# A change to a kernel

A Trainium2 kernel in Tile. Each change is traced through the code before it is run; then its result is given, and at the end why.

## The inputs

From the reference program:

~~~python
D_MODEL = 1024
BATCH = 1
SEQ = 1024
DEPTH = 2
CHUNK = 64
POOL_WINDOWS = (2, 4, 8, 16)
POOL_GROUPS = len(POOL_WINDOWS)
D_POOL = D_MODEL // 2
POOL_GW = D_POOL // POOL_GROUPS
D_CONV = D_MODEL // 2
CONV_WIDTH = 31
D_IN_EVEN = D_POOL + 2 * D_CONV
D_MIX_EVEN = D_POOL + D_CONV
SGU_LEN = 2 * CHUNK
SGU_HEADS = 4
D_SGU = D_MODEL
SGU_HD = D_SGU // SGU_HEADS
D_FF = 2816
FFN_CONV_WIDTH = 3
N_EVEN = (DEPTH + 1) // 2
N_ODD = DEPTH // 2
EPS = 1e-6
kernel_name = "pool_conformer_sgu_convffn_hybrid"
_first_inputs = setup_inputs
~~~

The reference program's inputs, by name, type and shape:

~~~text
x: float32 [1, 1024, 1024]
ev_w_in: float32 [1, 1024, 1536]
ev_pool_w: float32 [1, 4, 128, 128]
ev_pool_scale: float32 [1, 512]
ev_conv_w: float32 [1, 31, 512]
ev_conv_b: float32 [1, 512]
ev_cn_g: float32 [1, 512]
ev_cn_b: float32 [1, 512]
ev_w_out: float32 [1, 1024, 1024]
od_w_in: float32 [1, 1024, 2048]
od_vn_g: float32 [1, 1024]
od_vn_b: float32 [1, 1024]
od_w_s: float32 [1, 4, 128, 128]
od_b_s: float32 [1, 4, 128]
od_w_out: float32 [1, 1024, 1024]
ffn_w_up: float32 [2, 1024, 5632]
ffn_conv_w: float32 [2, 3, 5632]
ffn_conv_b: float32 [2, 5632]
ffn_w_down: float32 [2, 2816, 1024]
mix_norm_g: float32 [2, 1024]
ffn_norm_g: float32 [2, 1024]
final_norm_g: float32 [1024]
~~~

## The kernel

This version passes the check below. Parts that the changes do not touch are left out, as marked.

~~~python
from contextlib import ExitStack, contextmanager, nullcontext
import numpy as np
import concourse.bass as bass
import concourse.tile as tile
from concourse import mybir
from concourse._compat import with_exitstack
from concourse.masks import make_identity
F32 = mybir.dt.float32
F32R = mybir.dt.float32r
BF16 = mybir.dt.bfloat16
AF = mybir.ActivationFunctionType
ALU = mybir.AluOpType
PSUM = bass.MemoryType.PSUM
P = 128
D = 1024
S = 1024
HS = S // 2
KT = D // P
DP = 512
WINDOWS = (2, 4, 8, 16)
CW = 31
DFF = 2816
NF = DFF // P
NB = 2
PAD = 32
NSIDE = (9, 6, 8, 12)
BUFS = {"wr": 2, "wh": 4}
FFN_BUFS = {"hl": 4, "raw": 2, "z": 3}
LEAD = 6
LN0 = (36, 10, 4)
LN1 = (8, 10, 5)
WARM = 9
N0LAG = (20, 33)
NORM_LAG = ((8, 10), (6, 5))
EPS = 1e-6
COLS = {}
_n = 0
for _name, _w in (
    ("mix_g", 2 * KT),
    ("ffn_g", 2 * KT),
    ("fin_g", KT),
# ... lines 42 to 47 left out
    ("vn_b", KT),
    ("fconv_w", 2 * 3 * 2 * NF),
    ("fconv_b", 2 * 2 * NF),
):
    COLS[_name] = _n
    _n += _w
NCOLS = _n
@with_exitstack
def trunk_kernel(ctx: ExitStack, tc: tile.TileContext, a: dict, out: bass.AP):
    nc = tc.nc
    xT, cols_d = a["xT"], a["cols"]
    const = ctx.enter_context(tc.tile_pool(name="const", bufs=1))
    xpool = ctx.enter_context(tc.tile_pool(name="xpool", bufs=1))
    actp = ctx.enter_context(tc.tile_pool(name="actp", bufs=28))
    npool = ctx.enter_context(tc.tile_pool(name="npool", bufs=2))
    tiny = ctx.enter_context(tc.tile_pool(name="tiny", bufs=2))
    weights = {t: ctx.enter_context(tc.tile_pool(name=t, bufs=n)) for t, n in BUFS.items()}
    now = {"turn": {}}
    @contextmanager
    def stage(name, psum):
        with (
            tc.tile_pool(name=name, bufs=1, reuse_waits="tile") as mp,
            tc.tile_pool(name=f"ps_{name}", bufs=psum, space=PSUM, reuse_waits="tile") as pp,
        ):
            now.update(mp=mp, pp=pp)
            yield mp
    def buf(tag, shape, dtype, name):
        return weights[tag].tile(shape, dtype, tag=tag, name=name)
    def ffn_buf(tag, dtype, name, own=None):
        if own is None and tag != "z":
            own = now["turn"][tag] = not now["turn"].get(tag, False)
        if own is False:
            return buf({"raw": "wr", "hl": "wh"}[tag], [P, 2, HS], dtype, name)
        return now["mp"].tile([P, 2, HS], dtype, tag=tag, name=name, bufs=FFN_BUFS[tag])
    def sooner(n):
        return tc.high_priority(offset=n)
    def ps(name):
        return now["pp"].tile([P, HS], F32, tag="pp", name=name)
    def ps2(name):
        return [ps(f"{name}_{h}") for h in range(2)]
    def width(h):
        return HS if h < 2 else HS // 2
    def half(h):
        lo = h * HS if h < 2 else HS + (h - 2) * HS // 2
        return slice(lo, lo + width(h))
    pend = []
    def later(n, fn):
        pend.append([n, fn])
    def tick(n=1):
        for p in pend:
            p[0] -= n
        while True:
            due = [p for p in pend if p[0] <= 0]
            if not due:
                return
            pend.remove(due[0])
            due[0][1]()
    zero = const.tile([P, HS], BF16, name="zero")
    nc.vector.memset(zero, 0.0)
    ident = const.tile([P, P], F32, name="ident")
    make_identity(nc, ident)
    ones = const.tile([P, 1], F32, name="ones")
    nc.vector.memset(ones, 1.0)
    mean_c = const.tile([P, 1], F32, name="mean_c")
    nc.vector.memset(mean_c, 1.0 / DP)
    mhalf = const.tile([P, 4], F32, name="mhalf")
    nc.vector.memset(mhalf, -0.5)
    inv_cnt = const.tile([P, 16], F32, name="inv_cnt")
    for t in range(16):
        nc.gpsimd.memset(inv_cnt[:, t : t + 1], 1.0 / (t + 1))
    table = const.tile([P, 1], F32, name="table")
    nc.scalar.activation(table, ones, AF.Sigmoid)
    g0 = const.tile([P, KT], F32, name="g0")
    nc.scalar.dma_start(g0, cols_d[:, COLS["mix_g"] : COLS["mix_g"] + KT])
    cols = const.tile([P, NCOLS], F32, name="cols")
    def col(name, i):
        c = COLS[name] + i
        return cols[:, c : c + 1]
    def split(src, H, L, leng=None):
        made = nc.scalar.copy(H, src)
        (leng or nc.gpsimd).tensor_tensor(L, src, H.bitcast(F32), op=ALU.subtract)
        return made
    def load_split(src_ap, shape, name, leng=None):
        raw = buf("wr", shape, F32, f"r_{name}")
        nc.sync.dma_start(raw, src_ap)
        H, L = [buf("wh", shape, F32R, f"{i}_{name}") for i in "HL"]
        split(raw, H, L, leng)
        return H, L
    def wtile(w_d, name, leng=None):
        return load_split(w_d, [P, KT, P], name, leng=leng)
    def mm3(outs, wH, wL, xs, first, last):
        for o, (xH, xL) in zip(outs, xs):
            nc.tensor.matmul(o, wH, xH, start=first, stop=False)
            nc.tensor.matmul(o, wH, xL, start=False, stop=False)
        for o, (xH, xL) in zip(outs, xs):
            nc.tensor.matmul(o, wL, xH, start=False, stop=last)
        tick(sum(o.shape[-1] for o in outs) / HS)
    def gemm_half(o, W, act, h, ks=range(KT)):
        for k in ks:
            mm3([o], W[0][:, k], W[1][:, k], [act[k][h]], k == 0, k == KT - 1)
    def gemm(W, act, name):
        pt = ps2(f"p_{name}")
        for k in range(KT):
            mm3(pt, W[0][:, k], W[1][:, k], act[k], k == 0, k == KT - 1)
        return pt
    def gemm_pair(Ws, act, name):
        pts = [[None, None] for _ in range(2)]
        for h in range(2):
            for i in range(2):
                pts[i][h] = ps(f"p_{name}{i}_{h}")
                gemm_half(pts[i][h], Ws[i], act, h)
        return pts
    def token_sums(st, srcs):
        for tb in range(srcs[0].shape[-1] // P):
            for i, s in enumerate(srcs):
                nc.tensor.matmul(
                    st[:, tb : tb + 1],
                    s[:, tb * P : (tb + 1) * P],
                    ones,
                    start=i == 0,
                    stop=i == len(srcs) - 1,
                )
    def rstd(st, n, scale, name):
        v = tiny.tile([P, n], F32, tag="v", name=f"v_{name}")
        nc.vector.tensor_scalar(v, st[:, :n], scale, EPS, op0=ALU.mult, op1=ALU.add)
        r = tiny.tile([P, n], F32, tag="r", name=f"r_{name}")
        nc.gpsimd.tensor_tensor(r, v, mhalf[:, :n], op=ALU.pow)
        return r
    def bcast(r, name):
        st = ps(f"bc_{name}")
        n = r.shape[-1]
        for tb in range(n):
            nc.tensor.matmul(
                st[:, tb * P : (tb + 1) * P],
                r[:, tb : tb + 1].broadcast_to([P, P]),
                ident,
                start=True,
                stop=True,
            )
        return st[:, : n * P]
    x = [xpool.tile([P, S], F32, name=f"x{k}") for k in range(KT)]
    class Norm:
        def __init__(self, gname, goff, name, pool=npool, tags=("acc", "sq")):
            self.g, self.off, self.name, self.pool, self.tags = gname, goff, name, pool, tags
            self.acc = [{} for _ in range(4)]
        def feed(self, k, h, eng=nc.vector):
            n = f"{self.name}{k}{h}"
            acc = self.acc[h]
            sq = self.pool.tile([P, width(h)], F32, tag=self.tags[eng in acc], name=f"sq_{n}", bufs=2)
            nc.scalar.activation(sq, x[k][:, half(h)], AF.Square)
            if eng in acc:
                eng.tensor_tensor(acc[eng], acc[eng], sq, op=ALU.add)
            else:
                acc[eng] = sq
        def apply(self, h, fn, d0, d1):
            n = f"{self.name}{h}"
            def stats():
                st = ps(f"st_{n}")
                token_sums(st, list(self.acc[h].values()))
                with sooner(300):
                    r = rstd(st, width(h) // P, 1.0 / D, n)
                later(d1, lambda: fn(h, bcast(r, n)))
            later(d0, stats)
        def to(self, act, pace):
            def fn(h, rb):
                def one(k):
                    hf = npool.tile([P, HS], F32, tag="hf", name=f"hf_{self.name}{k}{h}", bufs=3)
                    nc.vector.scalar_tensor_tensor(
                        hf, x[k][:, half(h)], col(self.g, self.off + k), rb, op0=ALU.mult, op1=ALU.mult
                    )
                    H, L = act_half(act, k, h)
                    split(hf, H, L, nc.vector if k % 2 == 0 else nc.gpsimd)
                for k in range(KT):
                    later(pace[h] * k, lambda k=k: one(k))
            return fn
    def new_act(n):
        return [[None, None] for _ in range(n)]
    def act_half(act, k, h):
        t = actp.tile([P, 2, HS], F32R, tag="act", name=f"act{k}{h}")
        act[k][h] = [t[:, i] for i in range(2)]
        return act[k][h]
    def out_proj(w_d, act, nxt, fin, name, order=range(KT)):
        for h in range(2):
            for m in range(KT):
                W = wtile(w_d[m], f"{name}{m}_{h}")
                o = ps(f"po_{name}{h}{m}")
                for i, k in enumerate(order):
                    mm3([o], W[0][:, k], W[1][:, k], [act[k][h]], i == 0, i == KT - 1)
                nc.vector.tensor_tensor(x[m][:, half(h)], o, x[m][:, half(h)], op=ALU.add)
                nxt.feed(m, h)
            nxt.apply(h, fin, *NORM_LAG[h])
    def put_set(sets, p, src, leng):
        t = actp.tile([P, 2, HS], F32R, tag="act", name="set")
        nc.scalar.copy(t[:, 0], src)
        leng.tensor_tensor(t[:, 1], src, t[:, 0].bitcast(F32), op=ALU.subtract)
        sets[p].append((t[:, 0], t[:, 1]))
    def new_sets():
        return {p: [] for p in range(1, 8)}
    def hf_tile(name):
        return npool.tile([P, HS], F32, tag="hf", name=name, bufs=3)
    def matmul3(o, H, L, xH, xL, first, last):
        nc.tensor.matmul(o, H, xH, start=first, stop=False, skip_group_check=True)
        nc.tensor.matmul(o, H, xL, start=False, stop=False, skip_group_check=True)
        nc.tensor.matmul(o, L, xH, start=False, stop=last, skip_group_check=True)
    def bank(tag, name):
        return now["pq"].tile([P, HS], F32, tag=tag, name=name)
    class Quad:
        def __init__(self, name, load, sets, evict):
            self.name, self.sets, self.evict = name, sets, evict
            self.load, self.a, self.sums = load, None, None
        def blocks(self, own=None):
            if self.a is None:
                self.a = self.load(own)
            return self.a
        def parts(self, src, name, own=None):
            t = ffn_buf("hl", F32R, f"w{name}_{self.name}", own)
            H, L = [t[:, i].rearrange("p (k c) -> p k c", c=P) for i in range(2)]
            nc.scalar.copy(H, src)
            nc.gpsimd.tensor_tensor(L, src, H.bitcast(F32), op=ALU.subtract)
            return H, L
        def operand(self, p):
            a11, a12, a21, a22 = self.blocks()
            if p == 5:
                s = ffn_buf("hl", F32, f"S_{self.name}")
                self.sums = [s[:, i].rearrange("p (k c) -> p k c", c=P) for i in range(2)]
                s1, s2 = self.sums
                nc.gpsimd.tensor_tensor(s1, a21, a22, op=ALU.add)
                nc.gpsimd.tensor_tensor(s2, s1, a11, op=ALU.subtract)
            if p == 7:
                s3, s4 = self.sums
                nc.gpsimd.tensor_tensor(s3, a11, a21, op=ALU.subtract)
                nc.gpsimd.tensor_tensor(s4, a12, s4, op=ALU.subtract)
            src = {1: a11, 2: a12, 4: a22}[p] if p in (1, 2, 4) else self.sums[{5: 0, 6: 1, 7: 0, 3: 1}[p]]
            return self.parts(src, p)
        def product(self, W, B, o, start):
            for k in range(4):
                matmul3(o, W[0][:, k], W[1][:, k], *B[k], start and k == 0, k == 3)
                tick()
        def copy_on(self, tag, src):
            o = bank(tag, f"{tag}_{self.name}")
            if (tag, now["primed"].get(tag, 0)) in (("qb", 0), ("qb", 1), ("qe", 0), ("qe", 1)):
                now["primed"][tag] = now["primed"].get(tag, 0) + 1
                nc.tensor.matmul(o, zero[:, :P], zero, start=True, stop=True)
            nc.scalar.copy(o, src)
            return o
        def step(self, p):
            W, B = self.operand(p), self.sets[p]
            if p == 1:
                self.qa = bank("qa", f"qa_{self.name}")
                self.product(W, B, self.qa, True)
                self.qb = self.copy_on("qb", self.qa)
            elif p == 5:
                self.qe = bank("qe", f"qe_{self.name}")
                self.product(W, B, self.qe, True)
                self.s5 = hf_tile(f"s5_{self.name}")
                nc.scalar.copy(self.s5, self.qe)
            elif p == 6:
                self.product(W, B, self.qb, False)
                nc.vector.tensor_tensor(self.qe, self.qb, self.s5, op=ALU.add)
            elif p == 2:
                self.product(W, B, self.qa, False)
                self.evict(0, 0, self.qa)
            elif p == 7:
                self.product(W, B, self.qb, False)
                c22 = ps(f"c22_{self.name}")
                nc.vector.tensor_tensor(c22, self.qb, self.s5, op=ALU.add)
                self.evict(1, 1, c22)
            elif p == 3:
                self.product(W, B, self.qe, False)
                self.evict(0, 1, self.qe)
            else:
                self.product(W, B, self.qb, False)
                self.evict(1, 0, self.qb)
        def ready(self, own):
            with sooner(1000 if own else 0):
                a = self.blocks(own)
                self.W = {i: self.parts(a[i], f"e{i}", own) for i in (0, 2, 1, 3)}
        def early(self):
            W, o = self.W, [None, None]
            self.on = [None, None]
            for part in range(2):
                o[part] = bank("qa", f"qa_{self.name}")
                self.product(W[2 * part], self.sets[1], o[part], True)
                with sooner(200):
                    self.on[part] = self.copy_on(("qb", "qe")[part], o[part])
            for part in range(2):
                self.product(W[2 * part + 1], self.sets[2], o[part], False)
                with sooner(200):
                    self.evict(part, 0, o[part])
        def late(self):
            for part in range(2):
                for i, p in enumerate((5, 3)):
                    self.product(self.W[2 * part + i], self.sets[p], self.on[part], False)
                with sooner(200):
                    self.evict(part, 1, self.on[part])
    def run_quads(quads, n_early):
        for i, q in enumerate(quads[:n_early]):
            q.ready(i == 0)
        for q in quads[:n_early]:
            q.early()
        for q in quads[:n_early]:
            q.late()
        n = len(quads)
        order = [(n_early, 1), (n_early, 5)]
        for i in range(n_early, n):
            order += [(i, 6), (i, 2), (i + 1, 1), (i, 7), (i, 3), (i + 1, 5), (i, 4)]
        for i, p in order:
            if i < n:
                quads[i].step(p)
    def first_sets(nxt, sets):
        b0, b1 = [], []
        n = nxt.name
        def minus(eng, o, one, two):
            eng.tensor_tensor(o, one, two, op=ALU.subtract)
        def others(k):
            last = k == 3
            b12, b22 = b1[k][:, 0], b1[k][:, 1]
            t1, b21 = b0[k][:, 0], b0[k][:, 1]
            minus(nc.vector, t1, b22, t1)
            put_set(sets, 6, t1, nc.vector)
            t4 = hf_tile(f"t4_{n}") if last else b21
            minus(nc.gpsimd, t4, b21, t1)
            put_set(sets, 4, t4, nc.gpsimd)
            t3 = hf_tile(f"t3_{n}") if last else b12
            minus(nc.gpsimd, t3, b22, b12)
            put_set(sets, 7, t3, nc.vector)
        def fn(h, rb):
            def norm(k, o):
                nc.vector.scalar_tensor_tensor(
                    o, x[k][:, half(h)], col(nxt.g, nxt.off + k), rb, op0=ALU.mult, op1=ALU.mult
                )
            for k in range(4):
                b = actp.tile([P, 2, HS], F32, tag="act", name=f"b{h}_{n}{k}")
                (b1 if h else b0).append(b)
                for i in range(2):
                    norm(k + 4 * i, b[:, i])
                if h == 0:
                    for i in range(2):
                        put_set(sets, 1 + i, b[:, i], (nc.vector, nc.gpsimd)[i])
                else:
                    put_set(sets, 3, b[:, 1], nc.gpsimd)
                    t1 = b0[k][:, 0]
                    minus(nc.vector, t1, b[:, 0], t1)
                    put_set(sets, 5, t1, nc.vector)
                    later(14 + 6 * k, lambda k=k: others(k))
        return fn
    NP = NF // 2
    EARLY = 2
    def up(layer, sets, hid_d):
        stores = []
        def load(j):
            def fn(own=None):
                raws = []
                for part in range(2):
                    r = ffn_buf("raw", F32, f"r_u{layer}_{part}_{j}", own)
                    r = r.rearrange("p i (k c) -> p (i k) c", c=P)
                    nc.sync.dma_start(r, a["w_up"][layer, part * NF + j])
                    raws.append(r)
                return raws[0][:, :4], raws[0][:, 4:], raws[1][:, :4], raws[1][:, 4:]
            return fn
        def evict(j):
            z, edge, done, kept = [None, None], [None, None], [], []
            def new_z(part):
                if part == 1 and j == EARLY - 1:
                    return [
                        npool.tile([P, HS], F32, tag="sq", name=f"z{part}{h}_{layer}_{j}", bufs=2) for h in range(2)
                    ]
                t = ffn_buf("z", F32, f"z{part}_{layer}_{j}")
                return [t[:, h] for h in range(2)] + [t]
            def fn(part, h, src):
                f = part * NF + j
                w = [col("fconv_w", (layer * 3 + i) * 2 * NF + f) for i in range(3)]
                b = col("fconv_b", layer * 2 * NF + f)
                if z[part] is None:
                    z[part] = new_z(part)
                o = z[part][h]
                nc.scalar.activation(o, src, AF.Identity, bias=b, scale=w[2])
                for s in (1, 2):
                    nc.vector.scalar_tensor_tensor(
                        o[:, s:], src[:, : HS - s], w[2 - s], o[:, s:], op0=ALU.mult, op1=ALU.add
                    )
                done.append((part, h))
                if h == 0:
                    edge[part] = src[:, HS - 2 :]
                    if (part, 1) not in done:
                        if not kept:
                            kept.append(tiny.tile([P, 2, 2], F32, tag="edge", name=f"edge{layer}_{j}", bufs=3))
                        e = kept[0][:, part]
                        nc.scalar.copy(e, edge[part])
                        edge[part] = e
                if (part, 0) in done and (part, 1) in done:
                    o, e = z[part][1], edge[part]
                    for i, c, t in ((0, 1, 1), (0, 0, 0), (1, 1, 0)):
                        oc = o[:, i : i + 1]
                        nc.scalar.activation(oc, e[:, c : c + 1], AF.Identity, bias=oc, scale=w[t])
                if len(done) == 4:
                    for h in range(2):
                        sg = ps(f"sg{layer}_{j}{h}")
                        nc.scalar.activation(sg, z[1][h], AF.Sigmoid)
                        nc.vector.tensor_tensor(sg, z[1][h], sg, op=ALU.mult)
                        nc.vector.tensor_tensor(z[0][h], z[0][h], sg, op=ALU.mult)
                    if j < NF - 2:
                        nc.sync.dma_start(hid_d[j], z[0][2])
                    else:
                        stores.append(lambda: nc.sync.dma_start(hid_d[j], z[0][2]))
            return fn
        run_quads([Quad(f"u{layer}_{j}", load(j), sets, evict(j)) for j in range(NF)], EARLY)
        return stores
    def down(layer, hid_d, nxt, fin, stores):
        A, B = [[None] * 4 for _ in range(2)]
        hid, two_raw, s2 = {}, {}, {}
        s3_d = [tc.dram_tile([P, HS], F32, name=f"s3_{layer}_{i}") for i in range(NP)]
        def hidden(i):
            if i not in hid:
                b = []
                for f in (2 * i, 2 * i + 1):
                    t = actp.tile([P, 2, HS], F32, tag="act", name=f"hid{layer}_{f}")
                    nc.sync.dma_start(t, hid_d[f])
                    b += [t[:, 1], t[:, 0]]
                hid[i] = b
            return hid[i]
        def raw(tag, srcs, name):
            t = ffn_buf(tag, F32, f"d{name}_{layer}")
            for k, src in enumerate(srcs):
                made = nc.sync.dma_start(t[:, k], src)
            return t, made
        def block(r, c, i):
            return a["w_down"][layer, r, c, i]
        def tt(eng, o, one, two, op=ALU.subtract):
            eng.tensor_tensor(o, one, two, op=op)
        def operand_w(p, i):
            if p in (1, 2, 4, 7):
                if i % 2 == 0:
                    ii = range(i, min(i + 2, NP))
                    srcs = [s3_d[k] if p == 7 else block(*{1: (0, 0), 2: (0, 1), 4: (1, 1)}[p], k) for k in ii]
                    two_raw[p], made = raw("raw", srcs, f"{p}_{i}")
                    if stores and i == 2:
                        with tc.issue_after(made.ins):
                            while stores:
                                stores.pop(0)()
                src = two_raw[p][:, i % 2]
            elif p == 5:
                t, _ = raw("raw", [block(1, 0, i), block(1, 1, i)], f"5_{i}")
                src = t[:, 0]
                tt(nc.gpsimd, src, src, t[:, 1], ALU.add)
            elif p == 6:
                t, _ = raw("raw", [block(0, 0, i), block(1, 0, i)], f"6_{i}")
                z, _ = raw("z", [block(1, 1, i), block(0, 1, i)], f"3_{i}")
                s3, src = t[:, 0], t[:, 1]
                tt(nc.gpsimd, s3, s3, src)
                nc.sync.dma_start(s3_d[i], s3)
                tt(nc.vector, src, z[:, 0], s3)
                s2[i] = z[:, 1], src
            else:
                src, s2_i = s2.pop(i)
                tt(nc.gpsimd, src, src, s2_i)
            t = ffn_buf("hl", F32R, f"w{p}_{layer}_{i}")
            nc.scalar.copy(t[:, 0], src)
            tt(nc.gpsimd, t[:, 1], src, t[:, 0].bitcast(F32))
            return t[:, 0], t[:, 1]
        def operand(p, i):
            b11, b12, b21, b22 = hidden(i)
            if p == 5:
                tt(nc.vector, b11, b12, b11)
            elif p == 6:
                tt(nc.vector, b11, b22, b11)
            elif p == 7:
                tt(nc.vector, b12, b22, b12)
            src = {1: b11, 5: b11, 6: b11, 3: b22, 7: b12, 2: b21, 4: b21}[p]
            s = {p: []}
            put_set(s, p, src, nc.vector)
            if p == 2:
                tt(nc.vector, b21, b21, b11)
            return s[p][0]
        def product(q, O, W, X, first, last):
            c = slice(q * P, (q + 1) * P)
            matmul3(O[q], W[0][:, c], W[1][:, c], *X, first, last)
            tick()
        def step(p, i):
            O, first = {1: (A, True), 6: (A, False), 7: (A, False), 5: (B, True), 3: (B, False), 2: (B, True)}[p]
            first = first and i == 0
            W, X = operand_w(p, i), operand(p, i)
            for q in range(4):
                if first:
                    tag = (("qa", "qa", "qb", "qb"), ("qe", "qe", "pp", "pp"))[O is B][q]
                    O[q] = ps(f"p{p}_{layer}_{q}") if tag == "pp" else bank(tag, f"p{p}_{layer}_{q}")
                product(q, O, W, X, first, i == NP - 1)
        def take(O, q, part, h, final=False):
            m = 2 * q + part
            xs = x[m][:, half(h)]
            with sooner(100):
                nc.vector.tensor_tensor(xs, O[q], xs, op=ALU.add)
                if final:
                    nxt.feed(m, h)
        def takes(O, part, h, final=False):
            for q in range(4):
                take(O, q, part, h, final)
        def two(p, r, after_p, after_r):
            for i in range(NP + 2):
                if i < NP:
                    step(p, i)
                    if i == NP - 1:
                        after_p()
                if i >= 2:
                    step(r, i - 2)
            after_r()
        def x12():
            takes(A, 0, 0)
        two(1, 5, lambda: takes(A, 0, 1), lambda: takes(B, 1, 0))
        two(6, 3, x12, lambda: takes(B, 0, 0, True))
        for i in range(NP):
            step(7, i)
        takes(A, 1, 0, True)
        for i in range(NP):
            step(2, i)
        takes(B, 0, 1, True)
        nxt.apply(0, fin, 5, 8)
        tail = NP - 3
        ops = []
        for i in range(NP):
            ops.append((operand_w(4, i), operand(4, i)))
            if i < tail:
                for q in range(4):
                    product(q, A, *ops[i], False, False)
        for q in range(4):
            for i in range(tail, NP):
                product(q, A, *ops[i], False, i == NP - 1)
            take(A, q, 1, 1, True)
        nxt.apply(1, fin, *NORM_LAG[1])
    def ffn(layer, sets, nxt, fin):
        hid_d = [tc.dram_tile([P, 2, HS], F32, name=f"hid{layer}_{j}") for j in range(NF)]
        with (
            tc.tile_pool(name=f"pq{layer}", bufs=2, space=PSUM, reuse_waits="tile") as pq,
            stage(f"ffn{layer}", 2),
        ):
            now.update(pq=pq, primed={})
            stores = up(layer, sets, hid_d)
            down(layer, hid_d, nxt, fin, stores)
            while pend and layer == NB - 1:
                tick()
    with stage("mix0", 8) as mp:
        pw = mp.tile([P, 4, P], F32, name="pw")
        gl = [mp.tile([P, PAD + S], F32, name=f"gl{c}") for c in range(4)]
        for c in range(4):
            nc.gpsimd.memset(gl[c][:, :PAD], 0.0)
        y = [[None, None] for _ in range(4)]
        def conv(c, h, acc):
            def src(k):
                o = PAD + h * HS - (CW - 1 - k)
                return gl[c][:, o : o + HS]
            def w(k):
                return col("conv_w", c * CW + k)
            n = f"{c}{h}"
            nc.scalar.activation(acc, src(CW - 1), AF.Identity, bias=col("conv_b", c), scale=w(CW - 1))
            side = None
            for k in range(NSIDE[c]):
                pr = mp.tile([P, HS], F32, tag="pr" if k else "side", name=f"pr{n}_{k}", bufs=2)
                nc.scalar.activation(pr, src(k), AF.Copy, scale=w(k))
                if side is None:
                    side = pr
                else:
                    nc.gpsimd.tensor_tensor(side, side, pr, op=ALU.add)
            for k in range(CW - 2, NSIDE[c] - 1, -1):
                yield nc.vector.scalar_tensor_tensor(acc, src(k), w(k), acc, op0=ALU.mult, op1=ALU.add)
            if h == 0:
                y[c][0] = mp.tile([P, HS], F32, tag="y", name=f"y{c}0", bufs=4)
            else:
                y[c][1] = gl[c][:, PAD + HS :]
            nc.vector.tensor_tensor(y[c][h], acc, side, op=ALU.add)
        def convs(a_, b_, lead=0):
            runs = [conv(*i, ps("pc%d%d" % i)) for i in (a_, b_)]
            for step in range(lead):
                ins = next(runs[0])
            with tc.issue_after(ins.ins) if lead else nullcontext():
                while runs:
                    runs = [r for r in runs if next(r, None) is not None]
        n0 = [Norm("mix_g", 0, "n0"), Norm("mix_g", 0, "n0", mp, ("side", "pr"))]
        h0 = new_act(KT)
        rb = [mp.tile([P, HS], F32, tag="y", name=f"rb{h}", bufs=4) for h in range(2)]
        warm = ps("warm")
        for i in range(WARM):
            nc.tensor.matmul(warm[:, :P], ident, ident, start=True, stop=True)
        first = []
        for h in range(2):
            src = a["ev_in"][4 + 4 * h]
            raw = buf("wr", [P, KT, P], F32, f"r_first{h}")
            W = [buf("wh", [P, KT, P], F32R, f"{i}_first{h}") for i in "HL"]
            first.append(W)
            step = 4 if h else 2
            for lo in range(0, KT, step):
                ks = slice(lo, lo + step)
                nc.sync.dma_start(raw[:, ks], src[:, ks])
                last_split = split(raw[:, ks], W[0][:, ks], W[1][:, ks], nc.vector)
                if not h:
                    for k in range(lo, lo + step):
                        nc.sync.dma_start(x[k][:, half(0)], xT[k * P : (k + 1) * P, half(0)])
            if h:
                for k in range(KT):
                    nc.sync.dma_start(x[k][:, half(1)], xT[k * P : (k + 1) * P, half(1)])
        nc.scalar.dma_start(cols, cols_d)
        nc.sync.dma_start(pw, a["pool_w"].rearrange("g c d -> c g d"))
        for h in range(2):
            for k in range(KT):
                xk, g = x[k][:, half(h)], g0[:, k : k + 1]
                H, L = act_half(h0, k, h)
                made = nc.scalar.activation(H, xk, AF.Copy, scale=g)
                nc.vector.scalar_tensor_tensor(L, xk, g, H.bitcast(F32), op0=ALU.mult, op1=ALU.subtract)
        p0 = []
        def have_rb(h, p):
            nc.scalar.copy(rb[h], p)
            if h == 1:
                glu(0, *p0)
        for h in range(2):
            with tc.issue_after((made if h else last_split).ins):
                for k in range(KT):
                    n0[h].feed(k, h, nc.gpsimd if k % 2 and not h else nc.vector)
            n0[h].apply(h, have_rb, N0LAG[h], 3)
        def w_in(f):
            return wtile(a["ev_in"][f], f"win{f}")
        def glu(c, pv, pg):
            for h in range(2):
                g = gl[c][:, PAD + h * HS : PAD + (h + 1) * HS]
                nc.vector.tensor_tensor(g, pg[h], rb[h], op=ALU.mult)
                nc.scalar.activation(g, g, AF.Sigmoid)
                (nc.gpsimd if c else nc.vector).tensor_tensor(g, g, rb[h], op=ALU.mult)
                nc.vector.tensor_tensor(g, pv[h], g, op=ALU.mult)
        def val_gate(c):
            pv, pg = [gemm(w_in(f), h0, f"vg{f}") for f in (4 + c, 8 + c)]
            glu(c, pv, pg)
        ya = [None] * 4
        def pool_group(g, delay):
# ... lines 679 to 681 left out
            pa = actp.tile([P, S], F32, tag="act", name=f"pa{g}")
            for h in range(2):
                u = npool.tile([P, n], F32, tag="hf", name=f"u{g}{h}", bufs=3)
# ... lines 685 to 690 left out
                while width < w:
                    t = npool.tile([P, n], F32, tag="acc", name=f"s{g}{h}_{width}")
# ... lines 693 to 701 left out
            def mix():
                pt = ps2(f"ppool{g}")
                for h in range(2):
                    nc.tensor.matmul(pt[h], pw[:, g], pa[:, half(h)], start=True, stop=True)
                H, L = [actp.tile([P, S], F32R, tag="act", name=f"ya{i}{g}") for i in "HL"]
                sc = col("pool_scale", g)
                ya[g] = [(H[:, half(h)], L[:, half(h)]) for h in range(2)]
                for p, (H, L) in zip(pt, ya[g]):
                    nc.scalar.activation(H, p, AF.Copy, scale=sc)
                    nc.vector.scalar_tensor_tensor(L, p, sc, H.bitcast(F32), op0=ALU.mult, op1=ALU.subtract)
            later(delay, mix)
        yb = new_act(4)
        def ln(h, d):
            acc = None
            def center():
# ... lines 717 to 720 left out
                for c in range(4):
                    nc.vector.tensor_tensor(y[c][h], y[c][h], mb, op=ALU.subtract)
                    if c == 0:
                        acc = npool.tile([P, HS], F32, tag="acc", name=f"lacc{h}")
                        nc.scalar.activation(acc, y[c][h], AF.Square)
                    else:
                        sq = npool.tile([P, HS], F32, tag="sq", name=f"lsq{c}{h}", bufs=2)
# ... lines 728 to 730 left out
            def var():
                st = ps(f"st_ln{h}")
                token_sums(st, [acc])
                r = rstd(st, 4, 1.0 / DP, f"ln{h}")
                later(d[2], lambda: swish(r))
            def swish(r):
                rb = bcast(r, f"ln{h}")
                for c in range(4):
                    yt = y[c][h]
                    b = col("cn_b", c)
                    nc.vector.scalar_tensor_tensor(yt, yt, col("cn_g", c), rb, op0=ALU.mult, op1=ALU.mult)
                    sg = npool.tile([P, HS], F32, tag="hf", name=f"ysg{c}{h}", bufs=3)
                    nc.scalar.activation(sg, yt, AF.Sigmoid, bias=b)
                    nc.vector.scalar_tensor_tensor(yt, yt, b, sg, op0=ALU.add, op1=ALU.mult)
                    H, L = act_half(yb, c, h)
                    split(yt, H, L, nc.vector if c % 2 == 0 else nc.gpsimd)
# ... lines 747 to 750 left out
        def wout(m, ks, name):
            src = a["ev_out"][m : m + 2, :, ks].rearrange("m p k c -> p m k c")
            return load_split(src, [P, 2, 4, P], name)
        def out_ya():
            for m in range(KT):
                if m % 2 == 0:
                    W = wout(m, slice(0, 4), f"evoa{m}")
                pt = ps2(f"poa{m}")
                for k in (3, 2, 1, 0):
                    mm3(pt, W[0][:, m % 2, k], W[1][:, m % 2, k], ya[k], k == 3, k == 0)
                for h in range(2):
                    nc.vector.tensor_tensor(x[m][:, half(h)], pt[h], x[m][:, half(h)], op=ALU.add)
        def out_yb(h):
            for m in range(KT):
                if m % 2 == 0:
                    W = wout(m, slice(4, 8), f"evob{m}{h}")
                o = ps(f"pob{m}{h}")
                for k in range(4):
                    mm3([o], W[0][:, m % 2, k], W[1][:, m % 2, k], [yb[k][h]], k == 0, k == 3)
                nc.vector.tensor_tensor(x[m][:, half(h)], o, x[m][:, half(h)], op=ALU.add)
                n1.feed(m, h)
            n1.apply(h, to_h1, *((4, 4), NORM_LAG[1])[h])
# ... lines 773 to 793 left out
    with stage("mix1", 8) as mp:
        bias = mp.tile([P, KT, P], F32, name="bias")
        ws = mp.tile([P, 4, P], F32, name="ws")
# ... lines 797 to 814 left out
        def evict_u(j, pt):
            ut = actp.tile([P, S], F32, tag="act", name=f"ut{j}")
            for h in range(2):
                nc.scalar.activation(ut[:, half(h)], pt[h], AF.Gelu)
            u.append(ut)
# ... lines 820 to 826 left out
        def gate_in(h):
            for ch in range(2):
                pts = [ps(f"pv{h}{ch}_{i}") for i in range(4)]
                for k2 in range(4):
                    src = a["od_in"][k2 * 2 * P : (k2 + 1) * 2 * P, D + ch * HS : D + (ch + 1) * HS]
                    H, L = load_split(src.rearrange("(k p) c -> p k c", p=P), [P, 2, HS], f"wv{h}{ch}{k2}")
# ... lines 833 to 842 left out
                vt = mp.tile([P, 4, HS], F32, tag="v", name=f"v{h}{ch}", bufs=3)
# ... lines 844 to 846 left out
            st = tiny.tile([P, 4, 2, 6], F32, tag="bst", name=f"bst{h}", bufs=1)
            mv = tiny.tile([P, 4, 2], F32, tag="bmv", name=f"bmv{h}", bufs=1)
# ... lines 849 to 852 left out
            ve = tiny.tile([P, 4], F32, tag="v", name=f"ve{h}")
            nc.vector.tensor_scalar(ve, mv[:, :, 1], 1.0, EPS, op0=ALU.mult, op1=ALU.add)
            vr = tiny.tile([P, 4], F32, tag="r", name=f"vr{h}")
# ... lines 856 to 863 left out
        def spatial(h, j):
# ... lines 865 to 874 left out
            H, L = act_half(uv, j, h)
# ... lines 876 to 887 left out
    def final(h, rb):
        def store(k):
            xk = x[k][:, half(h)]
            nc.vector.scalar_tensor_tensor(xk, xk, col("fin_g", k), rb, op0=ALU.mult, op1=ALU.mult)
            nc.sync.dma_start(out[k * P : (k + 1) * P, half(h)], xk)
        for k in range(KT):
            later(0, lambda k=k: store(k))
    ffn(1, h3, n4, final)
def _tiles(w):
    k, f = w.shape
    return np.ascontiguousarray(w.reshape(k // P, P, f // P, P).transpose(2, 1, 0, 3))
def _blocks(w):
    k, m = w.shape
    t = w.reshape(k // P // 2, 2, P, m // P // 2, 2, P).transpose(4, 1, 0, 2, 3, 5)
    return np.ascontiguousarray(t.reshape(2, 2, k // P // 2, P, m // 2))
def _columns(v):
    return np.ascontiguousarray(v).reshape(-1, P).T
def kernel(**inputs):
# ... lines 906 to 939 left out
    aps = {
        k: nc.dram_tensor(f"in_{k}", v.shape, mybir.dt.from_np(v.dtype), kind="ExternalInput").ap()
        for k, v in arrays.items()
    }
    out = nc.dram_tensor("outT", (D, S), F32, kind="ExternalOutput").ap()
# ... lines 945 to 950 left out
~~~

## The check

Each version is built for the chip and then run in the instruction-level simulator with its race detector on. The run must end, and the outputs must be finite and agree with the reference within bounds. A version can fail by a data race, a semaphore race, a deadlock, NaN or inf, wrong values, a read of memory that it has not written, or a refusal by the build. The simulator fills memory that was never written with NaN and refuses most reads of bytes that still belong to an earlier tile. Tile gives a tile its slot at its first write; tiles of one tag take their slots in the order in which the code first writes them, while other ready work may be reordered; a deadlock over slots is found when the kernel is built.

## Change 1, to the kernel above

~~~diff
--- before.py
+++ after.py
@@ -32,6 +32,7 @@
 WARM = 9
 N0LAG = (20, 33)
 NORM_LAG = ((8, 10), (6, 5))
+SUM_STEPS = 22
 EPS = 1e-6
 COLS = {}
 _n = 0
@@ -340,13 +341,14 @@
                     self.product(self.W[2 * part + i], self.sets[p], self.on[part], False)
                 with sooner(200):
                     self.evict(part, 1, self.on[part])
-    def run_quads(quads, n_early):
+    def run_quads(quads, n_early, then):
         for i, q in enumerate(quads[:n_early]):
             q.ready(i == 0)
         for q in quads[:n_early]:
             q.early()
         for q in quads[:n_early]:
             q.late()
+        later(SUM_STEPS, then)
         n = len(quads)
         order = [(n_early, 1), (n_early, 5)]
         for i in range(n_early, n):
@@ -393,7 +395,7 @@
         return fn
     NP = NF // 2
     EARLY = 2
-    def up(layer, sets, hid_d):
+    def up(layer, sets, hid_d, sums_d):
         stores = []
         def load(j):
             def fn(own=None):
@@ -446,90 +448,107 @@
                         nc.scalar.activation(sg, z[1][h], AF.Sigmoid)
                         nc.vector.tensor_tensor(sg, z[1][h], sg, op=ALU.mult)
                         nc.vector.tensor_tensor(z[0][h], z[0][h], sg, op=ALU.mult)
+                    def store():
+                        nc.sync.dma_start(hid_d[j // 2][:, j % 2], z[0][2])
                     if j < NF - 2:
-                        nc.sync.dma_start(hid_d[j], z[0][2])
+                        store()
                     else:
-                        stores.append(lambda: nc.sync.dma_start(hid_d[j], z[0][2]))
+                        stores.append(store)
             return fn
-        run_quads([Quad(f"u{layer}_{j}", load(j), sets, evict(j)) for j in range(NF)], EARLY)
+        run_quads(
+            [Quad(f"u{layer}_{j}", load(j), sets, evict(j)) for j in range(NF)],
+            EARLY,
+            lambda: weight_sums(layer, sums_d),
+        )
         return stores
-    def down(layer, hid_d, nxt, fin, stores):
+    CHUNKS = 2 * NP
+    def weight_sums(layer, sums_d):
+        w = a["w_down"][layer]
+        def loads(n):
+            i, cs = n // 2, slice(n % 2 * 2 * P, (n % 2 + 1) * 2 * P)
+            ts = []
+            for c, tag in enumerate(("acc", "sq")):
+                t = npool.tile([P, 2, 2 * P], F32, tag=tag, name=f"ws{c}_{layer}_{n}", bufs=2)
+                nc.sync.dma_start(t, w[:, c, i, :, cs].rearrange("r p c -> p r c"))
+                ts.append(t)
+            def sums():
+                (a11, a21), (a12, a22) = [[t[:, r] for r in range(2)] for t in ts]
+                tt(nc.vector, a22, a21, a22, ALU.add)
+                tt(nc.vector, a21, a11, a21)
+                tt(nc.vector, a11, a22, a11)
+                tt(nc.vector, a12, a12, a11)
+                for t, d in zip(ts, sums_d):
+                    nc.sync.dma_start(d[i // 2][:, :, i % 2, cs], t)
+            return sums
+        def go(n, sums=None):
+            if sums:
+                sums()
+            if n < CHUNKS:
+                made = loads(n)
+                later(SUM_STEPS, lambda: go(n + 1, made))
+        go(0)
+    def tt(eng, o, one, two, op=ALU.subtract):
+        eng.tensor_tensor(o, one, two, op=op)
+    def down(layer, hid_d, sums_d, nxt, fin, stores):
         A, B = [[None] * 4 for _ in range(2)]
-        hid, two_raw, s2 = {}, {}, {}
-        s3_d = [tc.dram_tile([P, HS], F32, name=f"s3_{layer}_{i}") for i in range(NP)]
-        def hidden(i):
-            if i not in hid:
-                b = []
-                for f in (2 * i, 2 * i + 1):
-                    t = actp.tile([P, 2, HS], F32, tag="act", name=f"hid{layer}_{f}")
-                    nc.sync.dma_start(t, hid_d[f])
-                    b += [t[:, 1], t[:, 0]]
-                hid[i] = b
-            return hid[i]
-        def raw(tag, srcs, name):
-            t = ffn_buf(tag, F32, f"d{name}_{layer}")
-            for k, src in enumerate(srcs):
-                made = nc.sync.dma_start(t[:, k], src)
-            return t, made
-        def block(r, c, i):
-            return a["w_down"][layer, r, c, i]
-        def tt(eng, o, one, two, op=ALU.subtract):
-            eng.tensor_tensor(o, one, two, op=op)
+        one, two_, raws = {}, {}, {}
+        n_raw = [0]
+        def hidden(i, h):
+            d = one if h else two_
+            if i not in d:
+                t = actp.tile([P, 2, HS], F32, tag="act", name=f"hid{h}_{layer}_{i}")
+                nc.sync.dma_start(t, hid_d[i][:, :, h])
+                d[i] = [t[:, 0], t[:, 1]]
+            return d[i]
         def operand_w(p, i):
-            if p in (1, 2, 4, 7):
-                if i % 2 == 0:
-                    ii = range(i, min(i + 2, NP))
-                    srcs = [s3_d[k] if p == 7 else block(*{1: (0, 0), 2: (0, 1), 4: (1, 1)}[p], k) for k in ii]
-                    two_raw[p], made = raw("raw", srcs, f"{p}_{i}")
-                    if stores and i == 2:
-                        with tc.issue_after(made.ins):
-                            while stores:
-                                stores.pop(0)()
-                src = two_raw[p][:, i % 2]
-            elif p == 5:
-                t, _ = raw("raw", [block(1, 0, i), block(1, 1, i)], f"5_{i}")
-                src = t[:, 0]
-                tt(nc.gpsimd, src, src, t[:, 1], ALU.add)
-            elif p == 6:
-                t, _ = raw("raw", [block(0, 0, i), block(1, 0, i)], f"6_{i}")
-                z, _ = raw("z", [block(1, 1, i), block(0, 1, i)], f"3_{i}")
-                s3, src = t[:, 0], t[:, 1]
-                tt(nc.gpsimd, s3, s3, src)
-                nc.sync.dma_start(s3_d[i], s3)
-                tt(nc.vector, src, z[:, 0], s3)
-                s2[i] = z[:, 1], src
-            else:
-                src, s2_i = s2.pop(i)
-                tt(nc.gpsimd, src, src, s2_i)
+            if i % 2 == 0:
+                n = min(2, NP - i)
+                own = n_raw[0] % 3 == 0 if n_raw[0] >= 6 else None
+                t = ffn_buf("z" if own else "raw", F32, f"d{p}_{layer}_{i}")
+                n_raw[0] += 1
+                if p in (1, 2, 4):
+                    r, c = {1: (0, 0), 2: (0, 1), 4: (1, 1)}[p]
+                    src = a["w_down"][layer, r, c, i : i + n].rearrange("i p c -> p i c")
+                else:
+                    k, r = {6: (0, 0), 7: (0, 1), 3: (1, 0), 5: (1, 1)}[p]
+                    src = sums_d[k][i // 2][:, r, :n]
+                made = nc.sync.dma_start(t[:, :n], src)
+                if stores and i == 2:
+                    with tc.issue_after(made.ins):
+                        while stores:
+                            stores.pop(0)()
+                raws[p] = t
+            src = raws[p][:, i % 2]
             t = ffn_buf("hl", F32R, f"w{p}_{layer}_{i}")
             nc.scalar.copy(t[:, 0], src)
             tt(nc.gpsimd, t[:, 1], src, t[:, 0].bitcast(F32))
             return t[:, 0], t[:, 1]
         def operand(p, i):
-            b11, b12, b21, b22 = hidden(i)
+            b11, b21 = hidden(i, 1)
+            b12, b22 = hidden(i, 0) if p not in (1, 2) else (None, None)
             if p == 5:
                 tt(nc.vector, b11, b12, b11)
             elif p == 6:
                 tt(nc.vector, b11, b22, b11)
             elif p == 7:
                 tt(nc.vector, b12, b22, b12)
+            elif p == 4:
+                tt(nc.vector, b21, b21, b11)
             src = {1: b11, 5: b11, 6: b11, 3: b22, 7: b12, 2: b21, 4: b21}[p]
             s = {p: []}
             put_set(s, p, src, nc.vector)
-            if p == 2:
-                tt(nc.vector, b21, b21, b11)
             return s[p][0]
         def product(q, O, W, X, first, last):
             c = slice(q * P, (q + 1) * P)
             matmul3(O[q], W[0][:, c], W[1][:, c], *X, first, last)
             tick()
         def step(p, i):
-            O, first = {1: (A, True), 6: (A, False), 7: (A, False), 5: (B, True), 3: (B, False), 2: (B, True)}[p]
+            O, first = {2: (B, True), 1: (A, True), 5: (B, True), 6: (A, False), 3: (B, False), 7: (A, False)}[p]
             first = first and i == 0
             W, X = operand_w(p, i), operand(p, i)
             for q in range(4):
                 if first:
-                    tag = (("qa", "qa", "qb", "qb"), ("qe", "qe", "pp", "pp"))[O is B][q]
+                    tag = (("qb", "qb", "pp", "pp"), ("qe", "qe", "qa", "qa"))[O is B][q]
                     O[q] = ps(f"p{p}_{layer}_{q}") if tag == "pp" else bank(tag, f"p{p}_{layer}_{q}")
                 product(q, O, W, X, first, i == NP - 1)
         def take(O, q, part, h, final=False):
@@ -542,30 +561,26 @@
         def takes(O, part, h, final=False):
             for q in range(4):
                 take(O, q, part, h, final)
-        def two(p, r, after_p, after_r):
-            for i in range(NP + 2):
+        def two(p, r, lag, after_p, after_r):
+            for i in range(NP + lag):
                 if i < NP:
                     step(p, i)
                     if i == NP - 1:
                         after_p()
-                if i >= 2:
-                    step(r, i - 2)
+                if i >= lag:
+                    step(r, i - lag)
             after_r()
-        def x12():
-            takes(A, 0, 0)
-        two(1, 5, lambda: takes(A, 0, 1), lambda: takes(B, 1, 0))
-        two(6, 3, x12, lambda: takes(B, 0, 0, True))
-        for i in range(NP):
-            step(7, i)
-        takes(A, 1, 0, True)
-        for i in range(NP):
-            step(2, i)
-        takes(B, 0, 1, True)
+        two(2, 1, 3, lambda: takes(B, 0, 1), lambda: takes(A, 0, 1))
+        two(5, 6, 2, lambda: takes(B, 1, 0), lambda: takes(A, 0, 0))
+        two(3, 7, 2, lambda: takes(B, 0, 0, True), lambda: takes(A, 1, 0, True))
         nxt.apply(0, fin, 5, 8)
         tail = NP - 3
         ops = []
         for i in range(NP):
             ops.append((operand_w(4, i), operand(4, i)))
+            if i == 3:
+                for q in range(4):
+                    nxt.feed(2 * q, 1)
             if i < tail:
                 for q in range(4):
                     product(q, A, *ops[i], False, False)
@@ -575,14 +590,18 @@
             take(A, q, 1, 1, True)
         nxt.apply(1, fin, *NORM_LAG[1])
     def ffn(layer, sets, nxt, fin):
-        hid_d = [tc.dram_tile([P, 2, HS], F32, name=f"hid{layer}_{j}") for j in range(NF)]
+        hid_d = [tc.dram_tile([P, 2, 2, HS], F32, name=f"hid{layer}_{i}") for i in range(NP)]
+        sums_d = [
+            [tc.dram_tile([P, 2, 2, HS], F32, name=f"sums{layer}_{k}_{i}") for i in range((NP + 1) // 2)]
+            for k in range(2)
+        ]
         with (
             tc.tile_pool(name=f"pq{layer}", bufs=2, space=PSUM, reuse_waits="tile") as pq,
             stage(f"ffn{layer}", 2),
         ):
             now.update(pq=pq, primed={})
-            stores = up(layer, sets, hid_d)
-            down(layer, hid_d, nxt, fin, stores)
+            stores = up(layer, sets, hid_d, sums_d)
+            down(layer, hid_d, sums_d, nxt, fin, stores)
             while pend and layer == NB - 1:
                 tick()
     with stage("mix0", 8) as mp:
~~~

### Trace

**Step 1. Hunks in order.**
- `SUM_STEPS = 22` is a new constant. `run_quads` gains `then` and queues it with `later(SUM_STEPS, then)` after the `late()` loop.
- `up` takes `sums_d`. The store goes to `hid_d[j // 2][:, j % 2]`, and the last two stores are deferred.
- `weight_sums` is new: it uses npool tags `acc` and `sq`, sync DMAs, four VectorE ops per chunk, and DRAM `sums_d`. `tt` moves out of `down`.
- `hidden(i, h)` loads one half of two f rows, tag `act`.
- `operand_w` loads pairs from `w_down` or `sums_d`, with tags `raw`, `wr`, `z`.
- `operand` moves the b21 update from p=2 to p=4.
- `step` changes the PSUM tags. A was `qa,qa,qb,qb` and becomes `qb,qb,pp,pp`; B was `qe,qe,pp,pp` and becomes `qe,qe,qa,qa`.
- `two` gains `lag`. The phases become (2,1), (5,6), (3,7), then 4. Feeds of m=0,2,4,6 for h=1 move to i == 3.
- `ffn` declares `hid_d` as 11 tiles [P,2,2,HS] and `sums_d` as 2 × 6 tiles.

**Step 2. Are the sums right, and in the right place?** `ts[0]` holds a11, a21 and `ts[1]` holds a12, a22. The four ops give a22 ← a21+a22 = S1, a21 ← a11−a21 = S3, a11 ← S1−a11 = S2, a12 ← a12−S2 = S4. The reading table `{6: (0, 0), 7: (0, 1), 3: (1, 0), 5: (1, 1)}` asks for S2, S3, S4, S1, which matches. Chunk n=0 writes `d[0][:, :, 0, 0:256]`, n=11 gives i=5 and writes `d[2][:, :, 1, 256:512]`, and n=21 writes `d[5][:, :, 0, 256:512]`. The read at i=10 uses `n = min(2, 1) = 1`, so the unwritten half of `d[5]` is never touched.

**Step 3. Are all sums issued before `down` reads them?** `later` is queued after the early quads. The other 20 quads make 20·7·4 = 560 ticks. `go(n)` runs at tick 22(n+1), so `go(22)`, which issues the last `sums()`, runs at 506. The stores precede the reads in the code, and Tile's dependencies order the rest. The name `tt` is bound before any call.

**Step 4. npool slots.** `acc` and `sq` tiles are [P,2,256] F32, 2 KiB, no larger than the others. The `sq` pair serving as z for j=1 has its last access traced in quad 1's `late()`, before `go(0)`. `go(n)` issues the readers of chunk n−1 before loading chunk n. These tags hold no cycle.

**Step 5. Hidden data.** b11 and b21 were h=1 of f=2i and 2i+1; `one` holds `hid_d[i][:, :, 1]`, the same. `two_` holds h=0, which is b12, b22. p=2 and p=1 read raw values. p=5 makes T1 = b12−b11, p=6 makes T2 = b22−T1, p=3 reads b22, p=7 takes b22−b12, and p=4 takes b21−T2. The algebra is kept. The deferred stores of j=20, 21 are popped at `operand_w(2, 2)`, before `hidden(10, 1)` at `step(2, 10)`.

**Step 6. Output algebra.** (0,1) gets M2 from B and M1 from A. (1,0) gets M5, then M1+M6+M7. (0,0) gets M1+M6, then M5+M3. (1,1) gets A with M4. These agree with the old sums. The h=1 feeds of even m at i == 3 come after both additions.

**Step 7. Raw slots.** The raw sequence is 2_0, 2_2, 1_0, 2_4, 1_2, 2_6, then 1_4 in `z`. When a new tile is allocated, only the other product's tile is still needed, and each pool has at least two slots. The deferred z stores are traced before the first `z` allocation here. This closes.

**Step 8. PSUM slots.** `pq` has three tags of two banks and `stage(f"ffn{layer}", 2)` has tag `pp` with two, eight in all. With `[O is B]` false for A, `A[2]` and `A[3]` take `pp`, first written at `step(1, 0)`. A is accumulated by 1, 6, 7 and 4, and its last reader is `take(A, q, 1, 1, True)` after `product(q, A, *ops[i], False, i == NP - 1)`. So both `pp` slots are held until the end of product 4. Does anything need `pp` meanwhile?

**Step 9. The norm between.** `nxt.apply(0, fin, 5, 8)` is called just before product 4. Ticks there: i=0 gives 1–4, i=1 gives 5–8, i=2 gives 9–12, i=3 begins at 13. At tick 5 `stats` runs `st = ps(f"st_{n}")`, a `pp` tile. At tick 13 `fn(h, bcast(r, n))` takes another. Neither can be written until `A[2]` is released. Before the change B held `pp`, and it was released by `takes(B, 0, 1, True)` ahead of the apply; now the banks free there are `qe` and `qa`, which `ps` does not use.

**Step 10. Is that only a delay?** TensorE products that are ready may be placed ahead of the blocked `token_sums`, so the late slot alone need not stop the kernel. The question is whether those products depend on something behind the norm. For layer 1, `final` scales x in place and stores it, with no tagged tile, so the wait alone may resolve. For layer 0 the call of `ffn` is in a left-out part. Among the printed code, `Norm.to` is the handler that produces the normalised operands for the `gemm` path after `ffn0`; `first_sets` serves the FFNs and `final` the end.

**Step 11. Following `to` for layer 0.** `fn` queues `later(pace[h] * k, ...)`; k=0 has delay 0, so `one(0)` is traced in the same tick 13, during i=3. It makes `hf` from `rb`, then `act_half`, a tile of tag `act`. Then the loop reaches i=4, and `operand(4, 4)` calls `put_set`, again tag `act`. Tiles of one tag are first written in code order, so the i=4 set cannot be written before the norm's act tile, however many of the 28 slots are free. That act tile waits on `hf`, `hf` on `rb`, `rb` on the `pp` slots. Those wait on `take(A, 2, ...)`, which waits on `product(2, A, *ops[10], ...)`, which needs the sets of i=4 to 10. The chain closes on itself.

**Step 12. Can a free bank break it?** Both `pp` slots are A's, and the takes of q=0 and q=1 release only `qb`; they too come after the i=10 products. Nothing else releases `pp`.

**Step 13. Weighing.** The sums, indices, DRAM ranges and output algebra hold. The cycle of step 11 does not depend on timing: A's two `pp` banks, the norm's `pp` tiles, and the code order of tag `act`. What remains uncertain is the unseen call that names layer 0's handler. The forecast is a deadlock over slots, found at the build.

Verdict before the run: it deadlocks (chance of passing: 10 in 100).

### Result

The version deadlocked.

~~~text
DeadlockException: Deadlock detected!
Tile r_odu1_7737 (needed by I-7738, InstDMACopy from kernel.py::133) is waiting for a slot of tag 'wr' of pool 'wr' (bufs=2); all of that tag's slots are held by d4_0_10_7659, r_odu0_7731.
Tile w4_0_9_7652 (needed by I-7653, InstTensorCopy from kernel.py::523) is waiting for a slot of tag 'wh' of pool 'wh' (bufs=4); all of that tag's slots are held by w4_0_1_7439, w4_0_3_7488, w4_0_5_7564, w4_0_7_7624.
Tile st_n20_7449 (needed by I-7450, InstMatmult from kernel.py::164) is waiting for a slot of tag 'pp' of pool 'ps_ffn0' (bufs=2); all of that tag's slots are held by p1_0_2_6126, p1_0_3_6130.
Tile w4_0_10_7661 (needed by I-7662, InstTensorCopy from kernel.py::523) is waiting for a slot of tag 'hl' of pool 'ffn0' (bufs=4); all of that tag's slots are held by w4_0_2_7469, w4_0_4_7535, w4_0_6_7595, w4_0_8_7645.
If the tiles on a line above must be live at the same time, raise bufs= for their tag or give some of them another tag.
  line 964, in kernel: with tile.TileContext(nc, schedule_with_timeline_sim=True) as tc:
~~~

## Trying a fix

Steps 8 and 9 found this fault: `st_n20_7449` is layer 0's statistics tile, and `p1_0_2_6126` and `p1_0_3_6130` are `A[2]` and `A[3]`, which keep both `pp` slots through product 4. The `wr`, `wh` and `hl` lines show loads and splits queued behind that wait.

~~~diff
--- before.py
+++ after.py
@@ -549,5 +549,5 @@
             for q in range(4):
                 if first:
-                    tag = (("qb", "qb", "pp", "pp"), ("qe", "qe", "qa", "qa"))[O is B][q]
+                    tag = (("qa", "qa", "qb", "qb"), ("qe", "qe", "pp", "pp"))[O is B][q]
                     O[q] = ps(f"p{p}_{layer}_{q}") if tag == "pp" else bank(tag, f"p{p}_{layer}_{q}")
                 product(q, O, W, X, first, i == NP - 1)
~~~

A now uses `qa` and `qb`, two banks each, and B uses `qe` and `pp`. `takes(B, 0, 0, True)` frees both `pp` slots before `nxt.apply(0, fin, 5, 8)`. The total stays eight banks. B's first product waits for the last quad's `sg` tiles, whose readers stand earlier in the code, and product 5 follows `takes(B, 0, 1)`. The new phase order could still hide a slot or value fault, but the recounted orders close, so a pass is likely. Chance of passing: 88 in 100.

The patched version passed the check.

The run confirms that the reassignment removes the deadlock and that no second fault shows in this check; the patched version was not run on a chip. The patch cures the fault. It gives up one part of the change, A and B's new bank tags: B's `q == 2` and `q == 3` of product 2 now need `pp`, which the last quad's `sg` tiles use, where `qa` had served.

## Why change 1 failed

The rule, from the message: a tile keeps its slot until its uses are done, and a helper that draws on the same tag waits for that when all of that tag's slots are held. It decides the case because `stats` is traced at the fifth tick of product 4, while A's last reader is traced after the i = 10 products. Before the change B held `pp`, and `takes(B, 0, 1, True)` freed it ahead of the apply.

On a chip. The build stops while the instructions are being ordered, so no program exists and nothing reaches a chip.

The trace in hindsight. The forecast was right. Steps 8 and 9 decided it: A keeps both `pp` banks, and `st` asks for one at tick 5.

Step 10 is likely false in "may be placed ahead of the blocked `token_sums`". By that account the i = 1 to 3 products would run and free `w4_0_1` to `w4_0_3`; the message shows all three held. TensorE was likely kept in traced order behind `st_n20`.

Step 11's closing link, the `act` order at tick 13 and i = 4, is then not the one reported: no `act` line appears, and the stop is already at tick 5. It also rested on the left-out call that names layer 0's handler. For the same reason step 10's hope that layer 1 "may resolve" is doubtful (not run).

The patched version leaves the sums, indices and output algebra of steps 2, 5 and 6 as the change wrote them, and its pass bears them out.

To carry over. When a change reassigns PSUM tags among accumulators, list every helper that draws on the same tag while each accumulator is live, deferred callbacks included, and count the slots. Where the live accumulators hold every slot of the tag, check that the last read of one of them is traced before the helper's first write.
